# A change to a kernel

A Trainium2 kernel in raw Bass. Each change is traced through the code before it is run; then its result is given, and at the end why.

## The inputs

From the reference program:

~~~python
D_MODEL = 1024
BATCH = 1
SEQ = 1024
DEPTH = 2
DEC_BATCH = 1
DEC_SEQ = 32
PAST_LEN = 256
CHUNK = 64
Q_BLOCK = 128
N_A = (DEPTH + 1) // 2
N_B = DEPTH - N_A
PLE_DIM = 256
EPS = 1e-6
NEG = -1e30
H_A = 16
Q_RANK = 512
KV_RANK = 256
QK_NOPE = 64
QK_ROPE = 32
V_DIM = 64
ROPE_THETA = 10000.0
MLA_SCALE = (QK_NOPE + QK_ROPE) ** -0.5
H_B = 16
KV_H_B = 4
HD_B = 64
G_B = H_B // KV_H_B
FOX_SCALE = HD_B ** -0.5
FORGET_BIAS = 3.0
D_FF = ((8 * D_MODEL + 3 * 256 - 1) // (3 * 256)) * 256
kernel_name = "yoco_mla_fox_streaming_step"
_drawn_inputs = setup_inputs
def setup_inputs(seed: int = 0) -> dict:
    key = jax.random.key(seed)
    ks = iter(jax.random.split(key, 48))
    def nrm(shape, scale=1.0):
        return scale * jax.random.normal(next(ks), shape, jnp.float32)
    def gain(shape):
        return 1.0 + 0.05 * nrm(shape)
    d = D_MODEL
    return {
        "x_prompt": nrm((BATCH, SEQ, d)),
        "x_sample": nrm((DEC_BATCH, DEC_SEQ, d)),
        "p_prompt": nrm((DEPTH, BATCH, SEQ, PLE_DIM)),
        "p_sample": nrm((DEPTH, DEC_BATCH, DEC_SEQ, PLE_DIM)),
        "cache_ckv": nrm((N_A, DEC_BATCH, PAST_LEN, KV_RANK)),
        "cache_kr": nrm((N_A, DEC_BATCH, PAST_LEN, QK_ROPE)),
        "cache_k": nrm((DEC_BATCH, PAST_LEN, KV_H_B, HD_B)),
        "cache_v": nrm((DEC_BATCH, PAST_LEN, KV_H_B, HD_B)),
        "cache_logf": jax.nn.log_sigmoid(FORGET_BIAS + nrm((DEC_BATCH, PAST_LEN, H_B))),
        "w_dq": nrm((N_A, d, Q_RANK), d ** -0.5),
        "g_q": gain((N_A, Q_RANK)),
        "w_uq": nrm((N_A, Q_RANK, H_A * (QK_NOPE + QK_ROPE)), Q_RANK ** -0.5),
        "w_dkv": nrm((N_A, d, KV_RANK + QK_ROPE), d ** -0.5),
        "g_kv": gain((N_A, KV_RANK)),
        "w_uk": nrm((N_A, KV_RANK, H_A, QK_NOPE), KV_RANK ** -0.5),
        "w_uv": nrm((N_A, KV_RANK, H_A, V_DIM), KV_RANK ** -0.5),
        "w_oa": nrm((N_A, H_A * V_DIM, d), (H_A * V_DIM) ** -0.5),
        "g_shared": gain((d,)),
        "w_kb": nrm((d, KV_H_B * HD_B), d ** -0.5),
        "w_vb": nrm((d, KV_H_B * HD_B), d ** -0.5),
        "w_f": nrm((d, H_B), d ** -0.5),
        "b_f": FORGET_BIAS + 0.5 * nrm((H_B,)),
        "w_qb": nrm((N_B, d, H_B * HD_B), d ** -0.5),
        "w_ob": nrm((N_B, H_B * HD_B, d), (H_B * HD_B) ** -0.5),
        "g_mix_pre": gain((DEPTH, d)),
        "g_mix_post": gain((DEPTH, d)),
        "g_ffn_pre": gain((DEPTH, d)),
        "g_ffn_post": gain((DEPTH, d)),
        "w_gate": nrm((DEPTH, d, D_FF), d ** -0.5),
        "w_up": nrm((DEPTH, d, D_FF), d ** -0.5),
        "w_down": nrm((DEPTH, D_FF, d), D_FF ** -0.5),
        "w_ple": nrm((DEPTH, PLE_DIM, d), PLE_DIM ** -0.5),
        "g_ple_gate": gain((DEPTH, d)),
        "w_ple_gate": nrm((DEPTH, d, d), d ** -0.5),
        "g_ple_post": gain((DEPTH, d)),
    }
def setup_inputs(seed=0):
    import zlib
    import numpy as np
    out = dict(_drawn_inputs(seed))
    spreads = {}
    factors = {'g_ple_gate': 4.271}
    for name, (base, spread) in spreads.items():
        noise = np.random.default_rng([zlib.crc32(name.encode()), seed]).standard_normal(out[name].shape)
        drawn = base * np.exp(spread * noise) if base else spread * noise
        out[name] = __import__('jax').numpy.asarray(drawn.astype(out[name].dtype))
    for name, factor in factors.items():
        out[name] = (out[name] * factor).astype(out[name].dtype)
    return out
~~~

## The kernel

This version passes the check below. Parts that the changes do not touch are left out, as marked.

~~~python
import itertools
from contextlib import ExitStack
import concourse.bass as bass
from concourse import mybir
F32 = mybir.dt.float32
F32R = mybir.dt.float32r
ACT = mybir.ActivationFunctionType
ALU = mybir.AluOpType
AX = mybir.AxisListType
P = 128
D = 1024
KD = D // P
SEQ, DEC, PAST = 1024, 32, 256
T = SEQ + DEC
TK = T + PAST
NB = 3
TB = T // NB
KB = 4
TKB = TK // KB
KT = (TK + P - 1) // P
H = 16
Q_RANK, KV_RANK, NOPE, ROPE, VD = 512, 256, 64, 32, 64
KVH, HD = 4, 64
PLE = 256
F = 2816
NF = F // P
EPS = 1e-6
NEG = -1e30
FOX_SCALE = HD ** -0.5
UW = 1024
LIN = [("dkv", 2, None), ("kr", 1, None), ("dq", 4, None), ("uk", 2, None), ("uv", 2, None), ("uq", 6, None),
       ("cache", 1, None), ("oa", 8, None), ("ffn0", 3 * NF, None), ("pe0", 2, None), ("pg0", 8, None),
       ("kb", 2, "shared"), ("wf", 1, "shared"), ("vb", 2, "shared_v"), ("qb", 8, "mix_pre1"),
       ("ob", 8, None), ("ffn1", 3 * NF, None), ("pe1", 2, None), ("pg1", 8, None)]
GAINS = ["mix_pre0", "q", "mix_post0", "ffn_pre0", "ffn_post0", "ple_gate0", "ple_post0", "shared",
         "shared_v", "shared_v2", "mix_pre1", "mix_post1", "ffn_pre1", "ffn_post1", "ple_gate1",
         "ple_post1", "kv", "bf"]
GAIN_AT = {name: 8 * i for i, name in enumerate(GAINS)}
SLOTS = {"dkv": (0, 1), "kr": (2,), "dq": (0, 1, 2, 0), "uk": (1, 2), "uv": (0, 1), "cache": (2,),
         "oa": (0, 1, 0, 1, 2, 0, 1, 2), "pg": (2, 0, 1, 2, 0, 1, 2, 0), "kb": (1, 2), "wf": (0,), "vb": (1, 2)}
SLOTS["ob"] = SLOTS["oa"]
def slot_of(name, u):
    if name.startswith("ffn"):
        return u % 3
    at = SLOTS.get(name) or SLOTS.get(name[:2])
    return at[u] if at else u % 2
def unit_places():
    first, used, gained, uses = {}, {}, {}, {}
    at, use, gain = 0, [0, 0, 0], [0, 0, 0]
    for name, n, g in LIN:
        first[name], used[name], gained[name] = at, list(use), list(gain)
        at += n
        for u in range(n):
            s = slot_of(name, u)
# ... lines 55 to 68 left out
SB, NS = TB // 4, 4
# ... lines 70 to 74 left out
NORM_AT = {n: i for i, n in enumerate(NORMS)}
TILES = {"pre": KD, "post": KD, "q": Q_RANK // P, "kv": KV_RANK // P}
POST_GAIN = {"s2": "mix_post0", "s3": "ffn_post0", "s4": "ple_post0", "s5": "mix_post1",
             "s6": "ffn_post1", "s7": "ple_post1"}
PRE_GAIN = {"s0": "mix_pre0", "s2": "ffn_pre0", "s3": "ple_gate0", "s4": None, "s5": "ffn_pre1", "s6": "ple_gate1"}
def counted(f):
    out = [0]
    for n in NORMS:
        out.append(out[-1] + f(n[1]))
    return out
T_AT = counted(lambda kind: 0 if kind == "pre" else TILES[kind])
R_AT = counted(lambda kind: KD if kind == "post" else 0)
HI_AT = counted(lambda kind: 0 if kind == "post" else TILES[kind])
RSP_AT = counted(lambda kind: int(kind == "pre"))
LATE = (5, 6, 7)
NP = 3 * LATE[0]
PLACES = [(m, b) for m in range(LATE[0]) for b in range(NB)] + [(m, b) for b in range(NB) for m in LATE]
PLACE_AT = {x: n for n, x in enumerate(PLACES)}
LIN_OUT = {"s2": "oa", "s4": "pg0", "s5": "ob", "s7": "pg1"}
def in_turn(s, kind):
    return [((s, kind, b), j) for b in range(NB) for j in range(TILES[kind])]
ALTERNATE = ("s2", "s3", "s5", "s6")
AHEAD = 4
SQUARES = in_turn("s0", "pre") + in_turn("s1", "kv") + [(("s1", "q", b), m) for m in range(4) for b in range(NB)]
for _s in ("s2", "s3", "s4", "s5", "s6", "s7"):
    SQUARES += [((_s, "post", b), m) for m, b in PLACES] if _s in LIN_OUT else in_turn(_s, "post")
    if _s in ("s2", "s5"):
        SQUARES += [((_s, "pre", 0), j) for j in range(AHEAD)]
        for _j in range(KD - AHEAD):
            SQUARES += [((_s, "pre", 0), AHEAD + _j), ((_s, "pre", 1), _j)]
        SQUARES += [((_s, "pre", 1), j) for j in range(KD - AHEAD, KD)] + [((_s, "pre", 2), j) for j in range(KD)]
    elif _s in ALTERNATE:
        SQUARES += [((_s, "pre", b), j) for j in range(KD) for b in range(2)] + [((_s, "pre", 2), j) for j in range(KD)]
    elif _s != "s7":
        SQUARES += in_turn(_s, "pre")
SQ_AT = {x: n + 1 for n, x in enumerate(SQUARES)}
POOL_SUMS = {("s0", "pre", 0), ("s0", "pre", 2), ("s2", "pre", 0), ("s5", "pre", 0), ("s2", "pre", 2), ("s5", "pre", 2),
             ("s3", "pre", 0), ("s6", "pre", 0), ("s4", "pre", 0), ("s4", "pre", 2)}
POOL_SUMS |= {(s, "post", b) for s in ("s3", "s6") for b in range(NB)}
def ring_of(key):
    s, kind, b = key
    return "pre" if kind == "pre" and not (b == 1 and s in ALTERNATE) else "post"
ADD_AT, RINGS = {}, {"pre": [], "post": []}
for _x in SQUARES:
    if _x[1]:
        _e = int(_x[0] in POOL_SUMS)
        ADD_AT[_x] = (_e, 1 + sum(v[0] == _e for v in ADD_AT.values()))
        RINGS[ring_of(_x[0])].append(_x)
RING_AT = {x: n for r in RINGS.values() for n, x in enumerate(r)}
ORDER = [7, 6, 8, 0, 5, 4, 1, 2, 3]
STEPS = len(ORDER)
PAIR = 2 * STEPS
TURN_SLOTS = 4
PV_LAG, OUT_LAG, LOW_LAG = 2, 2, 4
RUNS = [(6, 7), (8,), (4, 5), (0, 1, 2, 3)]
RUN_STEPS = [5, 6, 6, 7, 8, 9, 10, 11, 12, 12, 13]
DRAIN = 5
def chunks_of(run):
    if run == (8,):
        return [[(k, 8) for k in range(3)]]
    rows = [[(k, t) for t in run if t >= k] for k in range(run[-1] + 1)]
    if len(run) == 2:
        every = sum(rows, [])
        return [every[k:k + 4] for k in range(0, len(every), 4)]
    return rows[:-2] + [rows[-2] + rows[-1]]
def flagged(run):
    every = chunks_of(run)
    return [(run, x, k == 0, k == len(every) - 1) for k, x in enumerate(every)]
CHUNKS = sum([flagged(_run) for _run in RUNS], [])
# ... lines 144 to 159 stand in the diff
    if run == (0, 1, 2, 3):
        return 3 * hp + PART_OF[8] + 1
    return 3 * (hp - 1) + PART_OF[7] + 1 if run == (6, 7) else None
def chunk(c):
    return CHUNKS[c % HC]
def step_of(c):
    return max(ORDER.index(t) for t in chunk(c)[0]) + c // HC * STEPS
def chunks_at(s):
    return [h * HC + k for h in (-1, 0, 1) for k, x in enumerate(RUN_STEPS) if h * STEPS + x == s]
def last_turn(s):
    tile = ORDER[s % STEPS]
    return s // STEPS * HC + max(k for k, x in enumerate(CHUNKS) if tile in [t for _, t in x[1]])
def turn_slot(c):
    p = c % (2 * HC)
    whole = 2 * HC // TURN_SLOTS * TURN_SLOTS
    return p % TURN_SLOTS if p < whole else p - 2 * HC + TURN_SLOTS
def slot_before(c):
    return next(b for b in range(c - 1, c - 2 * HC - 1, -1) if turn_slot(b) == turn_slot(c))
D_AT = [18 + (13 * d) // 3 for d in range(24)]
D_AT1 = [40 + 4 * d for d in range(24)]
D_AT2 = [10 + (10 * d) // 3 for d in range(24)]
E_AT2 = [110 + 3 * d for d in range(KD)]
SEVEN0 = 2
NZ = NF - SEVEN0
KH = KD // 2
HW = UW // 2
WEIGHT_SUM1, WEIGHT_SUM2, WEIGHT_SUM3, GATE_K1, GATE_K2, WEIGHT_SUM4, UP_K2, UP_K1 = range(8)
COUNTED = (WEIGHT_SUM1, WEIGHT_SUM2, WEIGHT_SUM3, GATE_K1, WEIGHT_SUM4, UP_K2)
GATES = (0, 2, 1)
QK_DMAS = (8, 8)
V_DMAS = 4
KR_DMAS = 6
HALF = ROPE // 2
QK_ROWS = NOPE + ROPE + 8
UQ_UNITS = [False, True, False, True, False, False]
UQ_TILES = ["qN0", "qN1", "qR1_0", "qR2_0", "qN2", "qN3", "qR1_1", "qR2_1", "qN4", "qN5", "qN6", "qN7"]
UQ_SLOTS = 3
MLA_SCALE = (NOPE + ROPE) ** -0.5
PER_UNIT = {"uq": 6, "qb": 3}
def group_at(name, u, b):
    if name in ("dkv", "kr"):
        return GROUP0["dkr"] + b * 3 + (u if name == "dkv" else 2)
    if name == "kb":
        return GROUP0["kb"] + b * 2 + u
    if name in ("oa", "ob", "pg0", "pg1"):
        return GROUP0[name] + PLACE_AT[u, b]
    return GROUP0[name] + u * NB + b
def unit_done(name, u):
    if name in ("uk", "uv", "vb"):
        per = {"uk": 4 * KB, "uv": KT, "vb": 0}[name]
        return GROUP0[name] + (u + 1) * per if per else GROUP0["vb"] + 9
    if name == "uq":
        return GROUP0["uq"] + 6 * (u + 1)
    return group_at(name, u, NB - 1) + 1
def build_program(nc, io):
    with ExitStack() as ctx:
        base = (nc.sbuf_base + 31) // 32 * 32
        end = nc.sbuf_usable_end
        def at(name, shape, dt, offset):
            n = 4
            for x in shape[1:]:
                n *= x
            n = (n + 31) // 32 * 32
            assert base + offset + n <= end, (name, base + offset + n - end)
            return nc.alloc_sbuf_tensor_at(name, shape, dt, offset=base + offset), offset + n
# ... lines 225 to 229 left out
        stgh, _ = at("stage_hi", [P, UQ_SLOTS, TK], F32R, up_h)
        stgl, _ = at("stage_lo", [P, UQ_SLOTS, TK], F32R, up_l)
        stvh, _ = at("stage_v_hi", [P, 2, 2, TK // 2], F32R, up_h)
        stvl, _ = at("stage_v_lo", [P, 2, 2, TK // 2], F32R, up_l)
# ... lines 234 to 250 left out
        ident_r, o = at("ident_r", [P, P], F32R, o)
# ... lines 252 to 283 left out
        mix, _ = at("token_sums", [P, KD, T], F32R, 0)
# ... lines 285 to 296 left out
        mraw, _ = at("mask_raw", [P, 2 * P], F32, yo + rows4)
        cc, _ = at("cached_latent", [P, 2, PAST], F32, yo + 2 * rows4)
# ... lines 299 to 318 left out
        pr, o = at("probs", [P, sum(KEYS)], F32, o)
        nmx, o = at("neg_max", [P, STEPS], F32, o)
        rsum, o = at("row_sum", [P, STEPS], F32, o)
        rinv, o = at("row_inv", [P, STEPS], F32, o)
# ... lines 323 to 328 left out
        ps = ctx.enter_context(nc.psum_tensor("ps", [P, 8, 512], F32))
# ... lines 330 to 380 left out
        at_s, at_t, at_pv = sem("at_scores"), sem("at_turned"), sem("at_pv")
        at_nm, at_r, at_p, at_lo, at_olo = (sem("at_negmax"), sem("at_rinv"), sem("at_probs"),
                                            sem("at_pt_lo"), sem("at_o_lo"))
        at_oadd = sem("at_o_lo_added")
        at_e, at_hi, at_ohi = sem("at_exp"), sem("at_pt_hi"), sem("at_o_hi")
# ... lines 386 to 389 left out
        def v_stage(buf, g, rows):
            return buf[0:rows, v_slot(g) // 2, v_slot(g) % 2, 0:512]
        def v_uses(slot, g):
            return sum(v_slot(x) == slot for x in range(g))
        def sum_tile(key):
            s, kind, b = key
            if kind in ("post", "q"):
                return sp[:, b, :]
            return sums["s0" if s == "s1" else s][:, cols_of(b)]
        def square_tile(key, j):
            if j == 0:
                return sum_tile(key)
            return (sqr if ring_of(key) == "pre" else sqp)[:, RING_AT[key, j] % 2, :]
        def added(key, j):
            e, n = ADD_AT[key, j]
            return n_add[e], n
        def lo_ready(key, j):
            return n_done, HI_AT[NORM_AT[key]] + j + 1
        def root_cols(k):
            return ps[0:SB, 6, NS * (k % 2):NS * (k % 2) + NS]
        def spread_to(kind):
            return ps[:, 6, 64:64 + TB] if kind == "pre" else ps[:, 7, 0:TB]
        def gain_col(name, j):
            at_g = GAIN_AT[name] + j
            return gains[:, at_g:at_g + 1]
        def bank(g):
            return (g - GROUP0["pg0"] if g >= GROUP0["pg0"] else g) % LBANKS
        halves_of = {n: (io[n + "_hi"], io[n + "_lo"]) for n in ("kA", "vA", "qN", "qR1", "qR2", "kB", "vB", "qB", "kr", "nck")}
        def qk_ready(layer, uses):
            return 16 * (uses * QK_DMAS[layer] + KR_DMAS + layer * (H // 2) * QK_DMAS[0])
        def v_ready(layer, uses):
            return 16 * V_DMAS * (uses + layer * (H // 2))
        def turned(c, buf):
            run, of, _, _ = chunk(c)
            n = len(of)
            v = ps[:, 4 + c % 2, :].rearrange("p (t q) -> p t q", q=P)
            if run != (8,):
                return [(buf[:, turn_slot(c), 0:n, :], v[:, 0:n, :])]
            return [(buf[:, turn_slot(c), 0:2, 0:DEC], v[:, 0:2, 0:DEC]),
                    (buf[0:DEC, turn_slot(c), 2, 0:DEC], v[0:DEC, 2, 0:DEC])]
        def last_tile(c):
            return max(chunk(c)[0], key=ORDER.index)
        def out_part(c, i, buf, half=0):
            tile = last_tile(c)
            hp = c // HC
            rows = slice(64 * (hp % 2), 64 * (hp % 2) + 64)
            pair = i + (-1 if c < 0 else 0)
            part = OUT_AFTER[tile]
            of = slice(half * VD, (half + 1) * VD)
            cols, src = ((slice(SEQ, T), ps[of, 6, 0:DEC]) if tile == 8 else
                         (slice(512, SEQ), ps[of, 7, :]) if tile > 3 else (slice(0, 512), ps[of, 6, :]))
            return buf[rows, pair, cols], src, 3 * hp + part + 1
        def out_sum(c):
            rows = slice(64 * (c // HC % 2), 64 * (c // HC % 2) + VD)
# ... lines 444 to 450 stand in the diff
            return buf[:, j % 4 // 2, j % 2 * HW:j % 2 * HW + HW]
        def block_source(j):
            return {WEIGHT_SUM1: wsum[:, 0, :], WEIGHT_SUM2: wsum[:, 0, :], WEIGHT_SUM3: wsum[:, 1, :],
                    WEIGHT_SUM4: wsum[:, 0, :], GATE_K1: wraw[:, 0, 0:HW], GATE_K2: wraw[:, 0, HW:UW],
                    UP_K1: wraw[:, 1, 0:HW], UP_K2: wraw[:, 1, HW:UW]}[j]
        def block_hi_done(layer, f, j):
            name = f"ffn{layer}"
            if j in (GATE_K2, UP_K1):
                slot = int(j == UP_K1)
                return w_hi[slot], f + (USED[name][slot] + 1)
            return z_hi, f * 6 + (6 * (NZ * layer - SEVEN0) + COUNTED.index(j) + 1)
        def block_ready(layer, f, j):
            name = f"ffn{layer}"
            if j in (GATE_K2, UP_K1):
                slot = int(j == UP_K1)
                return w_rdy[slot], f + (USED[name][slot] + 1)
            return z_rdy, f * 6 + (6 * (NZ * layer - SEVEN0) + COUNTED.index(j) + 1)
        def sum_made(layer, f, n):
            return z_sum, f * 4 + (4 * (NZ * layer - SEVEN0) + n)
        def product_done(layer, f, n):
            return z_pr, f * 5 + (5 * (NZ * layer - SEVEN0) + n)
        def part_added(layer, f, n):
            return z_c, f * 5 + (5 * (NZ * layer - SEVEN0) + n)
        def token_sum(n, i):
            lo, hi = {1: ((i, 0), (i, 2)), 2: ((KH + i, 1), (KH + i, 2)), 3: ((i, 1), (KH + i, 0))}[n]
            return (hi[0], cols_of(hi[1])), (lo[0], cols_of(lo[1]))
        TOKEN_SUMS = [(i, n) for i in range(KH) for n in (1, 3, 2)]
        def four_raw(i):
            return (sqr if i < 2 else part)[:, i % 2, :]
        block = ctx.enter_context(nc.Block())
        @block.sync
        def _(sp):
            def load_unit(name, slot, use, unit):
                if not (isinstance(use, int) and use == 0):
                    sp.wait_ge(w_rdy[slot], use)
                sp.dma_start(wraw[:, slot, :], io["units"][unit]).then_inc(w_raw[slot], 16)
            def lin_load(name, j):
                slot, use, _ = USES[name, j]
                load_unit(name, slot, use, UNIT0[name] + j)
            sp.dma_start(gains[:], io["gains"]).then_inc(const_in, 16)
            sp.dma_start(ident[:], io["ident"]).then_inc(const_in, 16)
            sp.dma_start(res[:, 0:4, cols_of(0)], io["xT"][:, 0:4, cols_of(0)]).then_inc(x_in[0], 16)
            lin_load("dkv", 0)
            sp.dma_start(res[:, 4:8, cols_of(0)], io["xT"][:, 4:8, cols_of(0)]).then_inc(x_half, 16)
            lin_load("dkv", 1)
            sp.dma_start(res[:, :, cols_of(1)], io["xT"][:, :, cols_of(1)]).then_inc(x_in[1], 16)
            lin_load("kr", 0)
            sp.dma_start(res[:, :, cols_of(2)], io["xT"][:, :, cols_of(2)]).then_inc(x_in[2], 16)
            sp.dma_start(mraw[:], io["masks"]).then_inc(mask_in, 16)
# ... lines 500 to 532 left out
            for g in range(2 * KT):
                half, kt = g // KT, g % KT
                rows = min(P, TK - kt * P)
                sp.wait_ge(lin_ev, GROUP0["uv"] + g + 1)
                for t, buf in zip(halves_of["vA"], (stvh, stvl)):
                    sp.dma_start(t[kt * P:kt * P + rows, half * 512:(half + 1) * 512],
                                 v_stage(buf, g, rows).bitcast(F32)).then_inc(sv_out[v_slot(g)], 16)
            def key_rope(b):
                for tiles, src in zip((kh, kl), halves_of["kr"]):
                    sp.dma_start(tiles[b][NOPE:NOPE + ROPE, :].bitcast(F32), src).then_inc(at_qk[b], 16)
                for n, (tile, width) in enumerate(((kh[b], TK), (qh[b], T), (kl[b], TK), (ql[b], T))):
# ... lines 544 to 561 left out
            def v_load(layer, b, kv):
                n = "AB"[layer]
                for x, part in enumerate(("hi", "lo")):
                    sp.dma_start(vv[b][:, 0:KT - 1, x, :].bitcast(F32), io[f"v{n}_{part}_full"][kv]).then_inc(at_v[b], 16)
                    sp.dma_start(vv[b][0:TK % P, KT - 1, x, :].bitcast(F32), io[f"v{n}_{part}_last"][kv]).then_inc(at_v[b], 16)
            def attn_loads(layer):
                def again(i, b, kv):
                    sp.wait_ge(at_s, i * PAIR + (layer * H * STEPS + (b - 1) * STEPS))
                    qk_load(layer, b, i * 2 + b, kv)
                    sp.wait_ge(at_pv, i * (2 * HC) + (layer * H * HC + (b - 1) * HC))
# ... lines 572 to 633 left out
            def tail_loads(layer):
                name = ("oa", "ob")[layer]
                sp.wait_ge(at_pv, (layer + 1) * H * HC)
# ... lines 637 to 641 left out
                for h, tile in enumerate((ph, praw)):
# ... lines 643 to 660 left out
                def tile_units(f):
                    for k, (s, df) in enumerate(((0, 1), (2, 0), (1, 1))):
# ... lines 663 to 741 left out
        def _(pool):
# ... lines 743 to 812 left out
            def normalise(layer):
                base_n = layer * H * STEPS
                with pool.Fori(0, H // 2) as i:
                    for s in range(PAIR):
                        k, tile = s % STEPS, ORDER[s % STEPS]
                        M = P if tile < 8 else DEC
                        p = pr[0:M, PROB_AT[tile]:PROB_AT[tile] + KEYS[tile]]
                        pool.wait_ge(at_r, i * PAIR + (base_n + s + 1))
                        pool.tensor_tensor(p, p, rinv[0:M, k:k + 1].to_broadcast((M, KEYS[tile])),
                                           ALU.mult).then_inc(at_p, 1)
            normalise(0)
            def tail_pool(layer):
                lin, s = ("oa", "ob")[layer], 2 + 3 * layer
                unit(lin, 0, (("uq", 4), ("qb", 6))[layer])
                pool.wait_ge(at_pv, (layer + 1) * H * HC)
# ... lines 828 to 957 left out
            for s, after in enumerate((("wf", 0), ("vb", 0))):
# ... lines 959 to 974 left out
        def _(pe):
# ... lines 976 to 984 left out
            def cols(key):
# ... lines 986 to 991 left out
                for s in range(NS):
                    mm = nc.tensor.matmul(root_cols(k)[:, s:s + 1], sum_tile(key)[:, s * SB:(s + 1) * SB], ones[:, 0:1],
                                          start=True, stop=True)
                mm.then_inc(n_col, 1)
            def spread(key):
# ... lines 997 to 1004 left out
                mm = nc.tensor.matmul(spread_to(kind), ones[0:SB, :], diag[0:SB].rearrange("p s t -> p (s t)"),
                                      start=True, stop=True)
                mm.then_inc(n_bc, 1)
            def group(g, slot, xh, xl, c, w=TB, K=KD, m=0, M=P, key=None, among=()):
                bank_free(g)
                out = ps[0:M, bank(g), 0:w]
                for k in range(K):
# ... lines 1012 to 1016 left out
                    ah, al = wcols(slot, (m * K + k) * P, M)
                    mm = three(out, ah, al, xh[:, k, c:c + w], xl[:, k, c:c + w], k == 0, k == K - 1)
                mm.then_inc(lin_rd, 1)
            def place(name, u, b, M=P, key=None, among=()):
                slot, use, _ = USES[name, u]
                pe.wait_ge(w_rdy[slot], use + 1)
                group(group_at(name, u, b), slot, nh, nl, b * TB, M=M, key=key, among=among)
# ... lines 1024 to 1027 left out
            for b in range(NB):
# ... lines 1029 to 1031 left out
                place("kr", 0, b, M=2 * ROPE)
            CHECK = {(0, 0): ("s0", "pre", 2), (0, 1): ("s1", "kv", 0), (0, 2): ("s1", "kv", 1), (1, 0): ("s1", "kv", 2),
                     (3, 2): ("s1", "q", 0)}
            for u in range(4):
                for b in range(NB):
                    n = CHECK.get((u, b))
                    place("dq", u, b, among=[(0, do(cols, n)), (4 if u < 3 else 6, do(spread, n))] if n else ())
            uk_norm = {1: do(cols, ("s1", "q", 1)), 3: do(spread, ("s1", "q", 1)),
                       5: do(cols, ("s1", "q", 2)), 8: do(spread, ("s1", "q", 2))}
            pe.wait_ge(n_done, HI_AT[NORM_AT["s1", "kv", 2] + 1])
            pe.wait_ge(cc_lo, 1)
            for u in range(2):
                slot, use, _ = USES["uk", u]
                pe.wait_ge(w_rdy[slot], use + 1)
                for m in range(4):
                    for b in range(KB):
                        n = (u * 4 + m) * KB + b
                        if n in uk_norm:
                            uk_norm[n]()
                        group(GROUP0["uk"] + n, slot, cvh, cvl, b * TKB, TKB, K=2, m=m)
            for half in range(2):
                pe.wait_ge(w_rdy[half], USED["uv"][half] + 1)
                for kt in range(KT):
                    g = GROUP0["uv"] + half * KT + kt
                    rows = min(P, TK - kt * P)
                    bank_free(g)
                    for k in range(2):
                        c = slice(kt * P, kt * P + rows)
                        bh, bl = wcols(half, k * 512, 512)
                        mm = three(ps[0:rows, bank(g), :], cvh[:, k, c], cvl[:, k, c], bh, bl, k == 0, k == 1)
                    mm.then_inc(lin_rd, 1)
            pe.wait_ge(n_done, HI_AT[NORM_AT["s1", "q", 2] + 1])
            for u, rope in enumerate(UQ_UNITS):
                pe.wait_ge(w_rdy[u % 2], u // 2 + USED["uq"][u % 2] + 1)
                for n in range(6):
                    m, b = (n % 2, n // 2) if rope else (n // NB, n % NB)
                    g = GROUP0["uq"] + 6 * u + n
                    pe.wait_ge(lin_ev, g - (LBANKS - 1))
                    for k in range(4):
                        ah, al = wcols(u % 2, (m * 4 + k) * P, P)
                        mm = three(ps[:, bank(g), 0:TB], ah, al, nh[:, k, cols_of(b)], nl[:, k, cols_of(b)], k == 0, k == 3)
                    mm.then_inc(lin_rd, 1)
            def attn_pe(layer):
                base_n = layer * H * STEPS
                pe.wait_ge(lin_ev, GROUP0[("oa", "ob")[layer]])
                def scores(pair_no, s, first):
                    hp, i = s // STEPS, ORDER[s % STEPS]
                    if s % STEPS == 0:
                        pe.wait_ge(at_qk[hp], pair_no * (16 * QK_DMAS[layer]) + qk_ready(layer, 1))
                        if first and layer:
                            pe.wait_ge(bias_one, 2)
                    if not (first and banks_before(s) < 0):
                        pe.wait_ge(at_e, pair_no * PAIR + (base_n + banks_before(s) + 1))
# ... lines 1085 to 1097 stand in the diff
                            mm = three(out, qh[hp][r, qc], ql[hp][r, qc], kh[hp][r, c:c + w], kl[hp][r, c:c + w],
                                       True, True)
                        else:
                            nc.tensor.matmul(out, qh[hp][:, qc], kh[hp][:, c:c + w], start=True, stop=False)
# ... lines 1102 to 1112 stand in the diff
                    if chunk(c)[2]:
                        pe.wait_ge(at_p, i * PAIR + (base_n + step_of(c) + 1))
                    if not (first and c < 2):
                        pe.wait_ge(at_lo, i * (2 * HC) + (base_c + c - 1))
                def turn(i, c, first):
                    run, of, _, _ = chunk(c)
                    M = P if run != (8,) else DEC
                    if run != (8,):
                        turn_waits(i, c, first)
                    for j, (kt, tile) in enumerate(of):
                        kr = P if (tile < 8 or kt < 2) else DEC
                        mm = nc.tensor.transpose(ps[0:kr, 4 + c % 2, j * P:j * P + M],
                                                 pr[0:M, PROB_AT[tile] + kt * P:PROB_AT[tile] + kt * P + kr],
                                                 ident[0:M, 0:M])
                    mm.then_inc(at_t, 1)
                def pv(i, c, first):
                    run, of, begins, ends = chunk(c)
                    hp = c // HC
                    if begins:
                        need = part_needed(run, hp)
                        if need is not None and not (first and need <= 0):
                            pe.wait_ge(at_olo, i * 6 + (3 * layer * H + need))
                    if c % HC == 0 and not (first and c == 0):
                        pe.wait_ge(at_v[hp % 2], (i + (-1 if c < 0 else 0)) * (16 * V_DMAS) + v_ready(layer, 1))
                    pe.wait_ge(at_lo, i * (2 * HC) + (base_c + c + 1))
                    def products(kt, j, n, tile, kr, M):
                        halves = vv[hp % 2][0:kr, kt if tile < 8 else 8 + kt, :, :].rearrange("p x d -> p (x d)")
                        q0 = tile % 4 * P if tile < 8 else 0
                        out = ps[:, 6 + tile // 4 if tile < 8 else 6, q0:q0 + (n - 1) * P + M]
                        for h, buf in enumerate((pth, ptl)):
                            p = buf[0:kr, turn_slot(c), j:j + n, 0:M]
                            mm = nc.tensor.matmul(out, halves, p.rearrange("p t q -> p (t q)") if n > 1 else p[:, 0, :],
                                                  start=kt == 0 and h == 0, stop=ends and j + n == len(of) and h == 1)
                        return mm
                    if run == (8,):
                        for j, (kt, tile) in enumerate(of):
                            mm = products(kt, j, 1, tile, P if kt < 2 else DEC, DEC)
                    else:
                        for kt, row in itertools.groupby(enumerate(of), lambda x: x[1][0]):
                            row = list(row)
                            mm = products(kt, row[0][0], len(row), row[0][1][1], P, P)
                    mm.then_inc(at_pv, 1)
                def pair(i, first, drain=False):
                    for s in range(DRAIN if drain else PAIR):
                        if not drain:
                            scores(i, s, first)
                        for c in chunks_at(s):
                            if c < 0 and first:
                                continue
                            sample = chunk(c)[0] == (8,)
                            if sample:
                                turn_waits(i, c, first)
                                pv(i, c - PV_LAG, first)
                            turn(i, c, first)
                            if (c >= PV_LAG or not first) and not sample:
                                pv(i, c - PV_LAG, first)
                    if drain:
                        for c in range(-PV_LAG, 0):
                            pv(i, c, False)
                pair(0, True)
                with pe.Fori(1, H // 2) as i:
                    pair(i, False)
                pair(H // 2, False, True)
            attn_pe(0)
            def ple_group(layer, b, m):
                n = 24 * layer + b * KD + m
                slot, use, _ = USES[f"pe{layer}", m // 4]
                if b == 0 and m % 4 == 0:
                    pe.wait_ge(w_rdy[slot], use + 1)
                if m == 0:
                    pe.wait_ge(pb_in[b], 16 * (layer + 1))
                    pe.wait_ge(f_lo, 3 * NF * (layer + 1))
                if n % 24 >= 3:
                    pe.wait_ge(pe_ev, n - 2)
                for k in range(2):
                    ah, al = wcols(slot, ((m % 4) * 2 + k) * P, P)
                    mm = three(ps[:, 3 + n % 3, 0:TB], ah, al, pb[:, b, 0, k, :], pb[:, b, 1, k, :], k == 0, k == 1)
                mm.then_inc(pe_rd, 1)
            def ffn_pe(layer):
                name = f"ffn{layer}"
                def ple(b, m):
                    ple_group(layer, b, m)
                u = USED[name]
                f0 = layer * NF
                s = f"s{2 + 3 * layer}"
                def down(f, par, d, last=False):
                    m, b = d % KD, d // KD
                    if d == 0:
                        pe.wait_ge(w_rdy[2], f + (u[2] + 1))
                    if m == 0:
                        pe.wait_ge(f_lo, f * 3 + (3 * f0 + b + 1))
                    if last and d < 2:
                        pe.wait_ge(f_sg, 3 * (f0 + NF - 1) + 2)
                    elif last or not (isinstance(f, int) and f == 0 and d < 2):
                        pe.wait_ge(f_acc, f * 24 + (24 * f0 + d - 1))
                    mm = three(ps[:, d % 2 if last else 6 + d % 2, 0:TB], wh[:, 2, m * P:(m + 1) * P],
                               wl[:, 2, m * P:(m + 1) * P], hh[par][:, b * TB:(b + 1) * TB], hl[par][:, b * TB:(b + 1) * TB],
                               True, True)
                    mm.then_inc(fd_rd, 1)
                def products(f, slot, b, n0, among=lambda n: None, key=None, first=False):
                    rd, freed = ((fg_rd, f_sg), (fu_rd, f_lo))[slot]
                    if not (first and layer == 0):
                        pe.wait_ge(freed, f * 3 + (3 * f0 + b - 2))
                    for k in range(KD):
                        if key is not None:
                            pe.wait_ge(*lo_ready(key, k))
                        xh, xl = nh[:, k, b * TB:(b + 1) * TB], nl[:, k, b * TB:(b + 1) * TB]
                        ah, al = wcols(slot, k * P, P)
                        for pas, (a, x) in enumerate(((ah, xh), (ah, xl), (al, xh))):
                            mm = nc.tensor.matmul(ps[:, 3 * slot + b, 0:TB], a, x, start=(k == 0 and pas == 0),
                                                  stop=(k == KD - 1 and pas == 2))
                            if k == KD - 1 and pas == 2:
                                mm.then_inc(rd, 1)
                            among(n0 + 3 * k + pas + 1)
                def first_tile():
# ... lines 1228 to 1235 left out
                    for b in range(NB):
                        for slot in range(2):
                            pe.wait_ge(w_rdy[slot], u[slot] + 1)
                            products(0, slot, b, 24 * (2 * b + slot), among, (s, "pre", b), True)
                def second_tile():
# ... lines 1241 to 1252 left out
                    for slot in range(2):
                        pe.wait_ge(w_rdy[slot], 1 + (u[slot] + 1))
                        for b in range(NB):
                            products(1, slot, b, 24 * (NB * slot + b), among)
                def rows(k0, b):
                    return lambda i: (nh[:, k0 + i, cols_of(b)], nl[:, k0 + i, cols_of(b)])
                def sums_of(n):
                    def of(i):
                        (k_hi, c_hi), (k_lo, c_lo) = token_sum(n, i)
                        return mix[:, k_hi, c_hi], mix[:, k_lo, c_lo]
                    return of
                def seven(f, among, last=False):
                    done = [0]
                    F3 = f * 3 + 3 * f0
                    def half(j, bank, x, start, stop, signal, onto=False):
                        for i in range(KH):
                            ah, al = [weight_block(w, j)[:, i * P:(i + 1) * P] for w in (wh, wl)]
                            xh, xl = x(i)
                            for pas, (a, x_) in enumerate(((ah, xh), (ah, xl), (al, xh))):
                                end = i == KH - 1 and pas == 2
                                mm = nc.tensor.matmul(ps[:, bank, 0:TB], a, x_, start=start and i == 0 and pas == 0,
                                                      stop=stop and end, skip_group_check=onto)
                                if end:
                                    mm.then_inc(signal, 1)
# ... lines 1277 to 1400 left out
            place("wf", 0, 0, M=H, among=[(2, do(cols, pre[1])), (6, do(spread, pre[1]))])
            place("wf", 0, 1, M=H, among=[(2, do(cols, pre[2])), (6, do(spread, pre[2]))])
            place("wf", 0, 2, M=H)
            pe.wait_ge(n_rsp, RSP_AT[NORM_AT["s4", "pre", 2] + 1])
            for tt in range(9):
                rows = min(P, T - tt * P)
                mm = nc.tensor.matmul(ps[0:rows, 6, tt:tt + 1], sums["s4"][:, tt * P:tt * P + rows], ones[:, 0:1],
                                      start=True, stop=True)
            mm.then_inc(v_col, 1)
# ... lines 1410 to 1412 left out
            for tt in range(9):
# ... lines 1414 to 1416 left out
                for k in range(KD):
                    bh, bl = wcols(1 + k // 4, (k % 4) * KVH * HD, KVH * HD)
                    c = slice(tt * P, tt * P + rows)
                    mm = three(ps[0:rows, bank(g), 0:KVH * HD], nh[:, k, c], nl[:, k, c], bh, bl, k == 0, k == KD - 1)
                mm.then_inc(lin_rd, 1)
            with pe.Fori(0, 4) as i:
                for s in range(2):
                    pe.wait_ge(w_rdy[s], i + (USED["qb"][s] + 1))
                    for b in range(NB):
                        n = GROUP0["qb"] + s * NB + b
                        pe.wait_ge(lin_ev, i * 6 + (n - (LBANKS - 1)))
                        for k in range(KD):
                            ah, al = wcols(s, k * P, P)
                            mm = three(ps[:, bank(n), 0:TB], ah, al, nh[:, k, cols_of(b)], nl[:, k, cols_of(b)],
                                       k == 0, k == KD - 1)
                        mm.then_inc(lin_rd, 1)
# ... lines 1433 to 1437 left out
        def _(act):
# ... lines 1439 to 1577 left out
            for u, rope in enumerate(UQ_UNITS):
# ... lines 1579 to 1589 left out
            def attn_act(layer):
                base_n, base_c = layer * H * STEPS, layer * H * HC
# ... lines 1592 to 1595 left out
                def exps(i, s, first):
                    tile = ORDER[s % STEPS]
                    if first and layer and tile == 0 and s < STEPS:
                        stored()
                    M = P if tile < 8 else DEC
                    k = s % STEPS
                    act.wait_ge(at_nm, i * PAIR + (base_n + s + 1))
                    if not (first and s < STEPS):
                        act.wait_ge(at_t, i * (2 * HC) + (base_c + last_turn(s - STEPS) + 1))
                    nc.scalar.activation(pr[0:M, PROB_AT[tile]:PROB_AT[tile] + KEYS[tile]], score_tile(tile), ACT.Exp,
                                         bias=nmx[0:M, k:k + 1], accum_out=rsum[0:M, k:k + 1]).then_inc(at_e, 1)
                def hi(i, c, first):
                    act.wait_ge(at_t, i * (2 * HC) + (base_c + c + 1))
                    if not (first and slot_before(c) < 0):
                        act.wait_ge(at_pv, i * (2 * HC) + (base_c + slot_before(c) + 1))
# ... lines 1611 to 1613 left out
                def outs(i, c):
                    if is_out(c):
                        dst, src, _ = out_part(c, i, nh)
                        act.wait_ge(at_pv, i * (2 * HC) + (base_c + c + 1))
                        nc.scalar.activation(dst, src, ACT.Copy).then_inc(at_ohi, 1)
                def pair(i, first, drain=False):
                    for s in range(DRAIN if drain else PAIR):
                        todo = [] if drain else [s]
                        if first and not layer and s == STEPS - 1:
# ... lines 1623 to 1997 left out
        def _(dve):
# ... lines 1999 to 2060 left out
            V.tensor_copy(ident_r[:], ident[:])
# ... lines 2062 to 2162 left out
            for u, rope in enumerate(UQ_UNITS):
# ... lines 2164 to 2175 left out
            def attention(layer):
                base_n, base_c = layer * H * STEPS, layer * H * HC
                def neg_max(i, s):
                    k, tile = s % STEPS, ORDER[s % STEPS]
                    M = P if tile < 8 else DEC
                    dve.wait_ge(at_s, i * PAIR + (base_n + s + 1))
                    V.tensor_reduce(nmx[0:M, k:k + 1], score_tile(tile), AX.X, ALU.max, negate=True).then_inc(at_nm, 1)
                def invert(i, s, first):
                    k, tile = s % STEPS, ORDER[s % STEPS]
                    M = P if tile < 8 else DEC
                    dve.wait_ge(at_e, i * PAIR + (base_n + s + 1))
                    if not (first and s < STEPS):
                        dve.wait_ge(at_p, i * PAIR + (base_n + s - STEPS + 1))
                    V.reciprocal(rinv[0:M, k:k + 1], rsum[0:M, k:k + 1]).then_inc(at_r, 1)
                def lo(i, c):
                    dve.wait_ge(at_hi, i * (2 * HC) + (base_c + c + 1))
                    for (dst, src), (hi, _) in zip(turned(c, ptl), turned(c, pth)):
                        last = V.tensor_tensor(dst, src, hi.bitcast(F32), ALU.subtract)
# ... lines 2194 to 2230 left out
            def ffn(layer):
                f0 = layer * NF
                s, sf = f"s{2 + 3 * layer}", f"s{3 + 3 * layer}"
                def regular(at):
                    return sorted([(p, "down", d) for d, p in enumerate(at)]
# ... lines 2236 to 2314 left out
                def tile(f, par, events, first=False):
                    for _, what, x in events:
# ... lines 2317 to 2326 left out
                        elif what == "sum":
# ... lines 2328 to 2348 left out
                def seven_events():
                    return sorted([(p, "down", d) for d, p in enumerate(D_AT)]
# ... lines 2351 to 2371 left out
                events += [(50 + 7 * k, "sum", k) for k in range(12)] + [(136 + i, "sum4", i) for i in range(KH)]
# ... lines 2373 to 2377 left out
                seven_tile(NF - 1, (NF - 1) % 2, sorted(
                    [(p, "down", d) for d, p in enumerate(D_AT2)] + [(p, "early", d) for d, p in enumerate(E_AT2)]
# ... lines 2380 to 2674 left out
    for name, n, _ in LIN:
        assert parts[name].shape == (n, P, UW), (name, parts[name].shape)
    return np.concatenate([parts[name] for name, _, _ in LIN])
def _gain_table(np, w):
    def tiles(v):
        return v.reshape(-1, P).T
    def eight(v, places):
        out = np.zeros((P, 8), v.dtype)
        t = tiles(v)
        for j, k in enumerate(places):
            out[:, j] = t[:, k]
        return out
    every = range(8)
    bf = np.zeros((P, 8), w["b_f"].dtype)
    bf[:H, 0] = w["b_f"]
    cols = {"mix_pre0": eight(w["g_mix_pre"][0], every), "q": eight(w["g_q"][0], [0, 1, 2, 3] * 2),
            "mix_post0": eight(w["g_mix_post"][0], every), "ffn_pre0": eight(w["g_ffn_pre"][0], every),
            "ffn_post0": eight(w["g_ffn_post"][0], every), "ple_gate0": eight(w["g_ple_gate"][0], every),
            "ple_post0": eight(w["g_ple_post"][0], every), "shared": eight(w["g_shared"], every),
            "shared_v": eight(w["g_shared"], [0, 0, 1, 1, 2, 2, 3, 3]),
            "shared_v2": eight(w["g_shared"], [4, 4, 5, 5, 6, 6, 7, 7]),
            "mix_pre1": eight(w["g_mix_pre"][1], every), "mix_post1": eight(w["g_mix_post"][1], every),
            "ffn_pre1": eight(w["g_ffn_pre"][1], every), "ffn_post1": eight(w["g_ffn_post"][1], every),
            "ple_gate1": eight(w["g_ple_gate"][1], every), "ple_post1": eight(w["g_ple_post"][1], every),
# ... lines 2699 to 2719 left out
def kernel(**w):
    import numpy as np
    import concourse.bacc as bacc
    from concourse.bass_utils import run_bass_kernel_spmd as run
# ... lines 2724 to 2756 left out
        for n, rows in (("qN", NOPE), ("qR1", HALF), ("qR2", HALF)):
# ... lines 2758 to 2771 left out
    r = run(nc, [arrays], core_ids=[0]).results[0]
# ... lines 2773 to 2783 left out
~~~

## The check

Each version is built for the chip and then run in the instruction-level simulator with its race detector on. The run must end, and the outputs must be finite and agree with the reference within bounds. A version can fail by a data race, a semaphore race, a deadlock, NaN or inf, wrong values, a read of memory that it has not written, or a refusal by the build. The simulator fills memory that was never written with NaN and refuses most reads of bytes that still belong to an earlier tile. The race detector takes semaphore waits and drains, with what follows from them, as order. Queue order serves between TensorE's matmuls and transposes, except in the row-tile case below; on another engine it does not order a compute instruction's write after an earlier compute instruction's read, whatever the distance. It also counts as data races, when nothing orders them, two engines on one PSUM bank and 32-partition quadrant, reads included; two matmuls from different row tiles of one tiling mode into one bank and quadrant; and two Pool instructions in which different Q7 cores both read or both write the same 16 partitions, the cores being counted from each operand's start partition. A wait on an engine's compute instruction covers its earlier compute instructions. Most reads of SBUF or PSUM bytes last written under another tensor's name are refused, padding included.

## Change 1, to the kernel above

~~~diff
--- before.py
+++ after.py
@@ -144,16 +144,16 @@
 HC = len(CHUNKS)
 assert HC == len(RUN_STEPS)
 KEYS = [(_i + 1) * P for _i in range(8)] + [DEC + PAST]
-S_BANK = {7: 0, 6: 2, 8: 0, 0: 1, 5: 2, 4: 0, 1: 2, 2: 3, 3: 2}
+S_COL = {7: 0, 6: 1024, 8: 0, 0: 512, 5: 1024, 4: 0, 1: 640, 2: 1536, 3: 1024}
 PROB_AT = {_i: sum(KEYS[:_i]) for _i in range(9)}
 OUT_PARTS = [(8,), (4, 5, 6, 7), (0, 1, 2, 3)]
 OUT_AFTER = {8: 0, 4: 1, 3: 2}
 PART_OF = {_i: _p for _p, _t in enumerate(OUT_PARTS) for _i in _t}
-def score_banks(s):
+def score_cols(s):
     i = ORDER[s % STEPS]
-    return range(S_BANK[i], S_BANK[i] + (KEYS[i] + 511) // 512)
+    return range(S_COL[i], S_COL[i] + KEYS[i])
 def banks_before(s):
-    return next(t for t in range(s - 1, s - STEPS - 1, -1) if set(score_banks(t)) & set(score_banks(s)))
+    return next(t for t in range(s - 1, s - STEPS - 1, -1) if set(score_cols(t)) & set(score_cols(s)))
 def part_needed(run, hp):
     if run == (8,):
         return 3 * (hp - 1) + PART_OF[0] + 1
@@ -444,7 +444,7 @@
             return osum[rows, 0:DEC if last_tile(c) == 8 else 512]
         def score_tile(tile):
             M = P if tile < 8 else DEC
-            return ps[0:M, 0:4, :].rearrange("p a b -> p (a b)")[:, 512 * S_BANK[tile]:512 * S_BANK[tile] + KEYS[tile]]
+            return ps[0:M, 0:4, :].rearrange("p a b -> p (a b)")[:, S_COL[tile]:S_COL[tile] + KEYS[tile]]
         def is_out(c):
             return chunk(c)[3] and last_tile(c) in OUT_AFTER
         def weight_block(buf, j):
@@ -1085,13 +1085,12 @@
                     qc = slice(i * P, i * P + (P if i < 8 else DEC))
                     M = P if i < 8 else DEC
                     k0, k1 = (0, (i + 1) * P) if i < 8 else (SEQ, TK)
-                    buf = S_BANK[i]
                     masked = layer == 1
-                    nb = 0
                     c = k0
                     while c < k1:
-                        w = min(512, k1 - c)
-                        out = ps[0:M, buf + nb, 0:w]
+                        at_bank, at_col = divmod(S_COL[i] + c - k0, 512)
+                        w = min(512 - at_col, k1 - c)
+                        out = ps[0:M, at_bank, at_col:at_col + w]
                         dg = masked and (c + w == k1 if i < 8 else c == k0)
                         if layer == 0:
                             r = slice(0, QK_ROWS)
@@ -1102,11 +1101,10 @@
                             mm = nc.tensor.matmul(out, ql[hp][0:HD + 2, qc], kl[hp][0:HD + 2, c:c + w], start=False,
                                                   stop=not dg)
                         if dg:
-                            dc = w - P if i < 8 else 0
-                            mm = nc.tensor.matmul(ps[0:M, buf + nb, dc:dc + M], ident_r[0:M, 0:M],
+                            dc = at_col + (w - P if i < 8 else 0)
+                            mm = nc.tensor.matmul(ps[0:M, at_bank, dc:dc + M], ident_r[0:M, 0:M],
                                                   mask_r[0:M, layer, 0:M], start=False, stop=True)
                         c += w
-                        nb += 1
                     mm.then_inc(at_s, 1)
                 base_c = layer * H * HC
                 def turn_waits(i, c, first):
~~~

### Trace

1. The diff, hunk by hunk.
 - Hunk 1: `S_BANK` (bank index) becomes `S_COL` (fp32 column over PSUM banks 0 to 3). `score_banks` becomes `score_cols`, and `banks_before` now intersects column ranges.
 - Hunk 2: `score_tile`, read by DVE `neg_max` and ACT `exps`, slices from `S_COL[tile]`.
 - Hunk 3: in `scores`, the PE output becomes `ps[0:M, at_bank, at_col:at_col + w]`; `buf` goes.
 - Hunk 4: the mask matmul column becomes `at_col + (w - P if i < 8 else 0)`; `nb` goes.
 - Semaphore touched through `banks_before`: the `at_e` wait value. No allocation changes.

2. Layout. `KEYS` is 128(i+1), and 288 for tile 8. One bank holds 512 columns.
 - Tile 7: 0 to 1024, banks 0 and 1.
 - Tile 6: 1024 to 1920, banks 2 and 3.
 - Tile 8: 0 to 288, bank 0.
 - Tile 0: 512 to 640, bank 1.
 - Tile 5: 1024 to 1792, banks 2 and 3.
 - Tile 4: 0 to 640, bank 0 and columns 0 to 128 of bank 1.
 - Tile 1: 640 to 896, columns 128 to 384 of bank 1.
 - Tile 2: 1536 to 1920, bank 3.
 - Tile 3: 1024 to 1536, bank 2.

 The only placement that really moves is tile 1, formerly bank 2. It now shares bank 1 with tile 4's tail and tile 0's columns without overlapping either.

3. Matmul splitting. Is any output across a bank or at a wrong column?
 - Tile 7: c=0 gives (0,0) with w=512; c=512 gives (1,0) with w=512.
 - Tile 4: (0,0) with w=512, then (1,0) with w=128.
 - Tile 1: divmod(640, 512) = (1,128), w = min(384, 256) = 256, one trip.
 - Tile 8: k0=1024, `S_COL[8] + c - k0` = 0, w=288.

 No output crosses a bank. Key slices `c:c + w` still cover k0 to k1. This closes.

4. Mask column, layer 1. For tile 1, dc = 128 + (256-128) = 256, so the mask lands on columns 256 to 384 of bank 1, which are keys 128 to 255, the diagonal block. For tile 4 the second trip has c+w = 640 = k1, so dc = 0 in bank 1, keys 512 to 639. For tile 8 dc = 0. The conditional is inside the parentheses, so precedence is right.

5. Accumulation bits. Tile 1's `start=True` clears the written bits of the whole of bank 1, as the Trainium skill's PSUM page says of the first matmul of a group. Can that break tile 4's sum? Tile 4's group in bank 1 has ended before tile 1's begins in PE program order, and data is not cleared. Nothing adds to tile 4 afterwards. Values are safe in this respect.

6. `banks_before` with `ORDER = [7, 6, 8, 0, 5, 4, 1, 2, 3]`.
 - Step 2 (tile 8) and step 3 (tile 0): step 0.
 - Step 4 (tile 5): step 1.
 - Step 5 (tile 4, 0 to 640): step 3 is tile 0, overlap, so step 3.
 - Step 6 (tile 1, 640 to 896): step 5 ends at 640, no overlap; step 4 starts at 1024, no; step 3 ends at 640, no; step 2, no; step 1, no; step 0 (0 to 1024), yes. Result 0.
 - Step 7 (tile 2) and step 8 (tile 3): step 4.
 - Step 9 (tile 7): step 6.
 - Step 10 (tile 6): step 8.

7. Step 6 in the first pair of layer 0. The line is `pe.wait_ge(at_e, pair_no * PAIR + (base_n + banks_before(s) + 1))`, which gives `at_e` >= 1. That is the exp of tile 7 only. PE then writes bank 1, columns 128 to 384, all 128 partitions. Readers of tile 4 in bank 1, columns 0 to 128, all 128 partitions, are `neg_max` of step 5 (DVE, after `at_s` >= 6) and `exps` of step 5 (ACT, after `at_nm` >= 6). Does anything between `scores(5)` and `scores(6)` order the exp before the new write?

8. PE instructions between them come from `chunks_at(5)`. `RUN_STEPS` has 5 at k=0; h=-1 would need 14, which is absent. So only c=0 runs, of run (6, 7). `turn_waits` waits `at_p` >= `step_of(0)` + 1 = 2; its `at_lo` wait is skipped because first and c<2, and `pv` is skipped because c < `PV_LAG` while first. The `at_p` increment of step 1 follows `at_r` >= 2, which follows `at_e` >= 2, that is the exp of tile 6 at step 1. The exp of step 5 is the sixth `at_e` increment.

9. Could `at_p` >= 2 carry the sixth exp by another route? Pool's `normalise` takes step 0, then step 1, needing only `at_r` >= 1 and 2. DVE's `invert` of step 1 waits only `at_e` >= 2 and `neg_max` waits only on `at_s`. DVE `lo` waits on `at_hi`, but chunk 0, the first of the kernel, has not been turned yet. The loop order of DVE is left out, so `neg_max(5)` may possibly precede `invert(1)` there and be covered. The ACT exp of step 5 cannot be covered: it would need a wait reaching `at_e` >= 6, and none stands on that path.

10. Does the disjointness of columns excuse it? The Trainium skill's PSUM page says that a collision is by bank and 32-partition quadrant, disjoint columns included, and tells an author to guard by bank, not address. TensorE writing bank 1 while ScalarE reads bank 1 in all four quadrants is that case. The check counts it as a data race. The old sets compared banks, so two tiles of one bank were never unordered.

11. The remaining places. Tiles 8 and 0 use banks 0 and 1, separate. Tile 4 writes bank 0 after the exp of step 3, which on ACT comes after tile 8's exp at step 2, so bank 0 is covered. Tile 2 in bank 3 follows step 4's exp; tile 3 in bank 2 likewise. Step 9 waits for the exp of step 6, whose wait covers step 5. Only tile 1 against tile 4 is open, and it recurs for each head.

12. Weighing. Shapes, values and mask positions hold, no wait is impossible, and every matmul output stays within its bank. The certain fault is step 6's wait dropping to step 0, leaving PE's write of bank 1 unordered with the ACT exp (and perhaps the DVE maximum) of tile 4. It is met in the first pair of layer 0. The forecast is a PSUM bank conflict reported as a data race.

Verdict before the run: it fails with a data race (chance of passing: 4 in 100).

### Result

The version failed with a data race.

~~~text
PsumBankConflict: PSUM bank conflict (core 0): PE WRITE(ps) and the earlier DVE READ(ps) both use PSUM bank 1, partitions 0-31, and nothing orders them: the earlier instruction is DVE instruction #270 and engine PE is only synchronized with DVE instructions through #266.
Prior Instruction I-16742 : DVE TensorReduce wait:S[at_scores]>=6 out=[dt.float32@neg_max_121_set+5:[[9, 128], [1, 1]]] in=[dt.float32@ps_set:[[4096, 128], [1, 640]]] op=AluOpType.max axis=AxisListType.X negate=True  update:S[at_negmax]++1
Current Instruction I-3917 :  PE Matmult wait:S[at_exp]>=1 out=[dt.float32@ps_set+640:[[4096, 128], [1, 256]]] in=[dt.float32r@k_hi0_112_set:[[1312, 104], [1, 256]], dt.float32r@q_hi0_110_set+128:[[1056, 104], [1, 128]]] start_tensor_calc=True stop_tensor_calc=False tile_size=(128, 128) tile_position=(0, 0) 
~~~

## Trying a fix

Steps 6, 7 and 10 found it. The PE write at `ps_set+640` waits only `S[at_exp]>=1`, while DVE #270 reads tile 4's 640 columns of `ps`; PE covers DVE through #266. `banks_before` must compare the 512-column banks of `score_cols`, keeping the packed placement.

~~~diff
--- before.py
+++ after.py
@@ -154,5 +154,6 @@
     return range(S_COL[i], S_COL[i] + KEYS[i])
 def banks_before(s):
-    return next(t for t in range(s - 1, s - STEPS - 1, -1) if set(score_cols(t)) & set(score_cols(s)))
+    return next(t for t in range(s - 1, s - STEPS - 1, -1)
+                if {c // 512 for c in score_cols(t)} & {c // 512 for c in score_cols(s)})
 def part_needed(run, hp):
     if run == (8,):
~~~

Step 6 now waits for the exp of step 5, which follows its DVE maximum, so both reads of bank 1 are covered. Step 9 still waits for step 6; the other steps keep their order. The new risk is a distance of one step, where the original had at least two: a left-out ACT or DVE loop could need later PE work before that exp. Chunks of step 5 are turned before `scores(6)`, so a deadlock is unlikely. Chance of passing: 90 in 100.

The patched version passed the check.

The run confirms the patch and shows that the one-step wait on the exp of step 5 does not deadlock; the patched version was not run on a chip. It cures the fault and adds no wait beyond the bank rule. Tile 1's scores can no longer overlap tile 4's maximum and exp. The packed columns stay, and tile 3 still waits for step 4, not step 6. The printed code shows no other place to mend.

## Why change 1 failed

The deciding rule is in the check and the Trainium skill's PSUM page: two engines conflict by bank and 32-partition quadrant, even at disjoint columns. Before the change tile 1 lay in bank 2, away from tile 4, and step 6 waited for step 4's exp, the last earlier user of that bank.

A chip would be exposed too: that page reports PSUM_COLLISION, status 1004, and wrong read data when such accesses overlap (not run here).

The trace in hindsight. The forecast was right. Steps 6, 7, 8 and 10 decided it, and they hold.

Step 9 left open whether `neg_max(5)` was covered, since the DVE loop order is left out. The message settles that: the DVE reduce is itself the unordered read. The ACT exp that step 9 called uncovered is not the named pair; by the printed waits it is open too. "it recurs for each head" in step 11 rests on DVE and ACT loop order that is left out, and the failing run stopped at the first pair. The trace named no second fault, and the patched version's pass shows none.

To carry over. When PSUM tiles are packed closer and a wait is computed from their overlap, compute the overlap in banks and quadrants rather than columns, and recompute the wait for every tile that now shares a bank and quadrant with another engine's reads or writes.
